# A change to a kernel

A Trainium2 kernel in raw Bass. Each change is traced through the code before it is run; then its result is given, and at the end why.

## The inputs

From the reference program:

~~~python
D_MODEL = 1024
BATCH = 1
SEQ = 512
DEPTH = 1
HEAD_DIM = 64
NSA_HEADS = 8
NSA_KV_GROUPS = 2
FOX_HEADS = 8
ROT_DIM = HEAD_DIM // 4
ROPE_THETA = 500000.0
CMP_BLOCK = 32
CMP_STRIDE = 16
SEL_BLOCK = 64
N_SEL = 8
WINDOW = 512
Q_BLOCK = 128
N_EXPERTS = 32
TOP_K = 4
D_FF = D_MODEL
SWIGLU_ALPHA = 1.702
SWIGLU_LIMIT = 7.0
MOE_BLOCK = 128
NORM_EPS = 1e-6
NEG = -1e30
FORCE_BONUS = 1e4
NSA_Q = NSA_HEADS * HEAD_DIM
NSA_KV = NSA_KV_GROUPS * HEAD_DIM
NSA_GATE = NSA_HEADS * 3
FOX_W = FOX_HEADS * HEAD_DIM
IN_SIZES = [NSA_Q, NSA_KV, NSA_KV, NSA_KV, NSA_KV, NSA_KV, NSA_KV, NSA_GATE, FOX_W, FOX_W, FOX_W, FOX_HEADS, D_MODEL, D_MODEL]
IN_COLS = sum(IN_SIZES)
IN_SPLITS = [int(v) for v in np.cumsum(IN_SIZES)[:-1]]
kernel_name = 'hybrid_nsa_fox_moe_block'
_drawn_inputs = setup_inputs
def setup_inputs(seed: int = 0) -> dict:
    key = jax.random.key(seed)
    ks = jax.random.split(key, 20)
    L, D, E, F = DEPTH, D_MODEL, N_EXPERTS, D_FF
    nrm = lambda k, shape: jax.random.normal(k, shape, jnp.float32)
    return {
        'x': nrm(ks[0], (BATCH, SEQ, D)),
        'positions': jax.random.randint(ks[1], (BATCH, 1), 0, 1024, jnp.int32) + jnp.arange(SEQ, dtype=jnp.int32)[None, :],
        'norm1_g': 1.0 + 0.02 * nrm(ks[2], (L, D)),
        'w_in': nrm(ks[3], (L, D, IN_COLS)) * D ** -0.5,
        'cmp_pos_emb': 0.1 * nrm(ks[4], (L, 2, CMP_BLOCK, HEAD_DIM)),
        'cmp_w1': nrm(ks[5], (L, 2, CMP_BLOCK * HEAD_DIM, HEAD_DIM)) * (CMP_BLOCK * HEAD_DIM) ** -0.5,
        'cmp_w2': nrm(ks[6], (L, 2, HEAD_DIM, HEAD_DIM)) * HEAD_DIM ** -0.5,
        'fox_f_bias': 2.0 + 0.5 * nrm(ks[7], (L, FOX_HEADS)),
        'w_proj_nsa': nrm(ks[8], (L, NSA_Q, D)) * NSA_Q ** -0.5,
        'w_proj_fox': nrm(ks[9], (L, FOX_W, D)) * FOX_W ** -0.5,
        'w_out': nrm(ks[10], (L, D, D)) * D ** -0.5,
        'norm2_g': 1.0 + 0.02 * nrm(ks[11], (L, D)),
        'router_w': nrm(ks[12], (L, D, E)) * D ** -0.5,
        'router_b': 0.01 * nrm(ks[13], (L, E)),
        'expert_w1': nrm(ks[14], (L, E, D, 2 * F)) * D ** -0.5,
        'expert_b1': 0.01 * nrm(ks[15], (L, E, 2 * F)),
        'expert_w2': nrm(ks[16], (L, E, F, D)) * F ** -0.5,
        'expert_b2': 0.01 * nrm(ks[17], (L, E, D)),
        'norm_f_g': 1.0 + 0.02 * nrm(ks[18], (D,)),
    }
def setup_inputs(seed=0):
    import zlib
    import numpy as np
    out = dict(_drawn_inputs(seed))
    spreads = {}
    factors = {'expert_b1': 8.0, 'expert_b2': 8.0, 'norm_f_g': 2.908}
    for name, (base, spread) in spreads.items():
        noise = np.random.default_rng([zlib.crc32(name.encode()), seed]).standard_normal(out[name].shape)
        drawn = base * np.exp(spread * noise) if base else spread * noise
        out[name] = __import__('jax').numpy.asarray(drawn.astype(out[name].dtype))
    for name, factor in factors.items():
        out[name] = (out[name] * factor).astype(out[name].dtype)
    return out
~~~

## The kernel

This version passes the check below. Parts that the changes do not touch are left out, as marked.

~~~python
from contextlib import ExitStack
import numpy as np
import concourse.bass as bass
from concourse import mybir
F32 = mybir.dt.float32
BF16 = mybir.dt.bfloat16
F16 = mybir.dt.float16
I32 = mybir.dt.int32
ALU = mybir.AluOpType
ACT = mybir.ActivationFunctionType
AX = mybir.AxisListType
P = 128
S = 512
D = 1024
NT = S // P
NK = D // P
DH = 64
NH = 8
G = 2
HPG = NH // G
CB, CS = 32, 16
NC = (S - CB) // CS + 1
ROT = DH // 4
E = 32
TOPK = 4
F = D
TG = 32
NG = 3
CAP = NG * TG
SLOTS = 576
MAX_EXTRA = (TOPK * S - 1) // (CAP + 1)
NX = 24
EPS = 1e-6
UNPLACED = 1024.0
HOT_PARTS = ((0, 4), (4, 16), (16, E))
NEG = -1e30
SCALE = DH ** -0.5
ALPHA, LIMIT = 1.702, 7.0
# ... lines 39 to 44 left out
P_LEN = 1280
PT_OFF = {0: 0, 1: 4, 3: 7, 2: 8}
# ... lines 47 to 54 left out
        self.eng, self.sem, self.n, self.turn = eng, sem, 0, 0
    def link(self, ins):
        ins.then_inc(self.sem, 1)
        self.n += 1
        self.eng.wait_ge(self.sem, self.turn + self.n)
# ... lines 60 to 73 left out
O_BANK, WORK = 6, 7
class Fills:
    def __init__(self, start, names, i=0):
        self.at = {n: start + k for k, n in enumerate(names)}
# ... lines 78 to 91 left out
def hybrid_block(nc, x, positions, norm1_g, w_in, cmp_pos_emb, cmp_w1, cmp_w2, fox_f_bias, w_proj_nsa,
                 w_proj_fox, w_out, norm2_g, router_w, router_b, expert_w1, expert_b1, expert_w2,
                 expert_b2, norm_f_g, rope_freqs, out):
    with ExitStack() as ctx:
        def sb(name, shape, dt=F32):
            return ctx.enter_context(nc.sbuf_tensor(name, shape, dt))
        def sem(name):
            return ctx.enter_context(nc.semaphore(name))
# ... lines 100 to 140 left out
        v_fox = sb("v_fox", [P, NT, P])
        pT = sb("pT", [P, 2, P_LEN])
# ... lines 143 to 146 left out
        mask = sb("mask", [P, S])
# ... lines 148 to 151 left out
        ident = sb("ident", [P, P])
# ... lines 153 to 162 left out
        lf = sb("lf", [P, 3, NT, NH])
        ones8, decay = oT_fox[0:NH, 0, :], oT_fox[0:NH, 1:3, :]
        pos_i = oT_fox[0:DH, 3, :].bitcast(I32)
        hid = pcT[:, :, :].rearrange("p a s -> p (a s)")[:, 0:3 * 2 * G * NC].rearrange(
# ... lines 167 to 170 left out
        ps = ctx.enter_context(nc.psum_tensor("ps", [P, 8, 512], F32))
        o_bank = ps[:, O_BANK, :]
        def work(b):
            return ps[:, b, :]
        def scores(h, t):
            bank, at = {3: (0, 0), 2: (1, 0), 0: (1, 384), 1: (2, 0)}[t]
# ... lines 177 to 190 left out
        dve_step = sem("dve_step")
# ... lines 192 to 200 left out
        sines = sem("sines")
# ... lines 202 to 213 stand in the diff
        scores_ready = sem("scores_ready")
# ... lines 215 to 220 left out
        pT_ready = sem("pT_ready")
        pT_free = sem("pT_free")
# ... lines 223 to 232 left out
        table_d = nc.dram_tensor("table", (S + 2, D), F32, kind="Internal").ap()
        y_d = nc.dram_tensor("y", (TOPK * S, D), F32, kind="Internal").ap()
        NOWHERE = TOPK * S
# ... lines 236 to 243 left out
        bias = pT_f[0:3 * E, 1024:1024 + 3 * D // 2].bitcast(BF16)
        b_cols = (slice(0, 2 * F), slice(2 * F, 3 * F))
        pick = pT_f[0:3 * E, 0:E * TG // 2].bitcast(BF16).rearrange("p (e m) -> p e m", e=E)
        pick_up, pick_down = (pT_f[0:3 * E, 512 + TG * n:512 + TG * (n + 1)].bitcast(BF16)
# ... lines 248 to 263 left out
        earlier, ones = (v_win[:, n, :].bitcast(F16)[:, 0:P] for n in range(2))
# ... lines 265 to 273 left out
        idx_x, idx_half, idx_quarter = (idx[:, E * n:E * n + E] for n in range(3))
# ... lines 275 to 278 left out
        row_of, row_pad = v_fox[0:CAP, 0, 0:E], v_fox[:, 0, E:3 * E]
# ... lines 280 to 287 left out
        xg = halves(oTn_f)
# ... lines 289 to 291 left out
        gt_b, up_b, sg_b, act_b = (v[:, 0:NG * 256].rearrange("p (g n) -> p g n", g=NG) for v in halves(mix_f))
# ... lines 293 to 295 left out
        hc_g, hc_u = ps[:, 0:NG, 0:256], ps[:, 0:NG, 256:512]
        y_ps = ps[:, 4:6, :].rearrange("p a b -> p (a b)")[:, 0:768]
        y_half = y_d.rearrange("a (h d) -> (a h) d", h=2)
        y_quarter = y_d.rearrange("a (h d) -> (a h) d", h=4)
        def turned_x2(u, c, end):
            return ps[:, 5 if u == 2 * NT - 1 and c >= 2 else u, c * P:end * P]
# ... lines 302 to 308 stand in the diff
        w_o_loaded = sem("w_o_loaded")
# ... lines 310 to 327 left out
        table_full = sem("table_full")
# ... lines 329 to 338 left out
        w1_used = sem("w1_used")
        w2_used = sem("w2_used")
        now_ready = sem("now_ready")
        xg_loaded = [sem("xg_loaded%d" % b) for b in range(2)]
        xT_full = sem("xT_full")
        xT_ready = sem("xT_ready")
        gt_ready = sem("gt_ready")
        hc_free = sem("hc_free")
# ... lines 347 to 357 left out
        ov_pe = sem("ov_pe")
# ... lines 359 to 365 left out
        ov_part = sem("ov_part")
        ov_done = sem("ov_done")
        glu_ready = sem("glu_ready")
        now_y_ready = sem("now_y_ready")
# ... lines 370 to 375 stand in the diff
            for t in range(NT):
# ... lines 377 to 389 left out
            def load_q(i):
                for a in range(G):
                    sp.dma_start(w_q[:, :, a * DH:(a + 1) * DH],
                                 w_in_v[:, :, bass.ds(C_Q + a * HPG * DH + i * DH, DH)]).then_inc(w_q_loaded, 16)
            def load_gate(c, b):
                for n, at in enumerate((C_GN, C_GF)):
                    sp.dma_start(w_gate[b][n], w_in_v[:, :, bass.ds(at + P * c, P)]).then_inc(w_gate_loaded[b], 16)
# ... lines 397 to 413 left out
            def load_fox(j, part):
                at = (C_FQ, C_FK, C_FV)[part]
# ... lines 416 to 462 left out
            def load_mix(c, b):
# ... lines 464 to 468 left out
                sp.dma_start(w["pf"][:, :, :], src[:, :, bass.ds(P * c, P)]).then_inc(s, 16)
# ... lines 470 to 479 left out
            for row in (0, S + 1):
                sp.dma_start(table_d[row:row + 1, :], zero_sb).then_inc(table_stored, 16)
# ... lines 482 to 494 left out
            def store_table(t):
                sp.wait_ge(x_normed, NT + t + 1)
                sp.dma_start(table_d[1 + t * P:1 + (t + 1) * P, :], xn2[:, t, :]).then_inc(table_stored, 16)
# ... lines 498 to 505 left out
            sp.wait_ge(out_full, 2 * NT)
# ... lines 507 to 512 stand in the diff
                for c in range(NK):
                    sp.wait_ge(w1_used, NK * (e - 1) + c + 1)
# ... lines 515 to 528 left out
            with sp.Fori(0, MAX_EXTRA) as o:
                with sp.If(total > o):
# ... lines 531 to 533 left out
                    sp.sem_inc(sp_took, 1)
                    sp.dma_start(over_f[0:CAP, 0:1], slots_d[bass.ds(first, CAP), :]).then_inc(ov_idx, 16)
                    for q in range(4):
                        part = slice(TG * q, TG * q + TG)
                        sp.dma_start(over_f[part, 1:2], slots_d[bass.ds(first + TG * (q // 2), TG), :]).then_inc(ov_idx, 16)
                        sp.dma_start(over_f[part, 2:3], slots_d[bass.ds(first + 2 * TG, TG), :]).then_inc(ov_idx, 16)
# ... lines 540 to 556 left out
        def _(pool):
            step = Steps(pool, pool_step)
            def take(semaphore, value):
                pool.wait_ge(semaphore, value)
                pool.sem_inc(pool_took, 1)
# ... lines 562 to 569 left out
            half = ROT // 2
# ... lines 571 to 631 left out
            for j in range(3):
                part = pick[E * j:E * (j + 1), :, :]
                pool.wait_ge(consts2, 6 + j)
                pool.affine_select(out=part, in_=part, compare_op=ALU.is_equal, fill=0.0, base=0,
                                   pattern=[[-1, E], [0, TG]], channel_multiplier=1).then_inc(consts2, 1)
# ... lines 637 to 642 stand in the diff
            def gathered(b):
                pool.indirect_dma_start(out=xg[b][0:CAP, :], out_offset=None, in_=table_d,
                                        in_offset=bass.IndirectOffsetOnAxis(ap=now_x[b][0:CAP, :], axis=0))\
                    .then_inc(xg_loaded[b], 16)
            def now_scatter(e, b):
                for cols, now in ((idx_half, now_half), (idx_quarter, now_quarter)):
                    col = cols[:, e:e + 1] if isinstance(e, int) else cols[:, bass.ds(e, 1)]
                    pool.tensor_copy(now[b], col).then_inc(now_y_ready, 1)
            def scattered(b):
                pool.indirect_dma_start(out=y_half, out_offset=bass.IndirectOffsetOnAxis(ap=now_half[b], axis=0),
                                        in_=yb[b][:, 0:512], in_offset=None, bounds_check=2 * NOWHERE - 1, oob_is_err=False)\
                    .then_inc(y_stored[b], 16)
                pool.indirect_dma_start(out=y_quarter, out_offset=bass.IndirectOffsetOnAxis(ap=now_quarter[b], axis=0),
                                        in_=yb[b][:, 512:768], in_offset=None, bounds_check=4 * NOWHERE - 1, oob_is_err=False)\
                    .then_inc(y_stored[b], 16)
# ... lines 658 to 667 stand in the diff
            for k in range(TOPK):
                pool.wait_ge(dest_ready, k + 1)
                for t in range(NT):
                    pool.indirect_dma_start(out=slots_d, out_offset=bass.IndirectOffsetOnAxis(
                        ap=dest_i[:, k, t:t + 1], axis=0), in_=slot_val[:, t, k:k + 1], in_offset=None)\
                        .then_inc(slots_stored, 16)
            pool.wait_ge(idx_ready, 4)
            def block(e, b, more, scatter):
                o = 1 - b
# ... lines 677 to 683 stand in the diff
                    take(y_ready, e)
                    picked(pick_down, e + 1, o, pick_down_ready)
                    now_scatter(e - 1, o)
                    take(now_y_ready, 2 * e)
# ... lines 688 to 706 left out
            pool.sem_inc(ov_over, 1)
            with pool.Fori(0, MAX_EXTRA) as o:
                with pool.If(total > o):
# ... lines 710 to 713 left out
                    pool.indirect_dma_start(out=xg[0][0:CAP, :], out_offset=None, in_=table_d,
                                            in_offset=bass.IndirectOffsetOnAxis(ap=now_x[0][0:CAP, :], axis=0))\
# ... lines 716 to 727 left out
        def _(act):
# ... lines 729 to 746 left out
            for c in range(0, NK, 2):
                b, n = pre("hT%d" % c)
                act.wait_ge(work_full[b], n + 1)
                act.activation(hT[:, c, :], work(b), ACT.Copy, scale=g1[:, c:c + 1]).then_inc(work_free[b], 1)
            for k, name in enumerate(("kc", "vc")):
                b, n = pre(name)
                act.wait_ge(work_full[b], n + 1)
                for g in range(G):
                    src = work(b)[g * DH:(g + 1) * DH, :]
                    act.activation(kv_c[0:DH, k, g, :], src, ACT.Copy).then_inc(act_step, 1)
                    last = act.activation(kv_c[DH:P, k, g, 0:S - 1], src[:, 1:S], ACT.Copy)
                last.then_inc(work_free[b], 1)
            for name, dst in (("ks", q_plain), ("kw", q_rope)):
                b, n = pre(name)
                act.wait_ge(work_full[b], n + 1)
                act.activation(dst[:, 0, :], work(b)[0:DH, :], ACT.Copy).then_inc(act_step, 1)
                act.activation(dst[:, 1, :], work(b)[DH:P, :], ACT.Copy).then_inc(work_free[b], 1)
                act.wait_ge(work_free[b], n + 1)
                act.sem_inc(raw_k_ready, 1)
# ... lines 766 to 769 left out
            for k in range(2):
# ... lines 771 to 773 left out
                act.activation(lf[:, 0, tt, :], src[:, :, N_VW - NH:], ACT.Copy).then_inc(act_step, 1)
                act.activation(v_win[:, tt, :], src[:, :, 0:P], ACT.Copy).then_inc(act_step, 1)
                act.activation(gates[:, :, tt].rearrange("p n t -> p t n"), src[:, :, P:N_VW - NH], ACT.Sigmoid)\
                   .then_inc(work_free[b], 1)
            def take_gate(fills, c, n, name):
                b, k = fills(name)
                dst = gate_raw[:, c, n, :] if isinstance(c, int) else \
                    gate_raw[:, bass.ds(c, 1), n, :].rearrange("p a s -> p (a s)")
                act.wait_ge(work_full[b], k + 1)
                act.activation(dst, work(b), ACT.Copy).then_inc(work_free[b], 1)
            def take_gates(c):
# ... lines 785 to 798 stand in the diff
                act.wait_ge(work_full[b], n + 1)
                act.activation(dst[0:DH, 0, :], work(b)[0:DH, :], ACT.Copy, scale=scale).then_inc(act_step, 1)
                act.activation(dst[0:DH, 1, :], work(b)[DH:P, :], ACT.Copy, scale=scale).then_inc(work_free[b], 1)
# ... lines 802 to 804 left out
            act.sem_inc(q_ready, 1)
            take_gates(3)
            def exps(u, h):
                act.wait_ge(max_ready, u + 1)
                for t in range(NT):
                    last = act.activation(probs[:, h, P_OFF[t]:P_OFF[t] + P * (t + 1)], scores(h, t), ACT.Exp,
                                          bias=ngm[:, h, t:t + 1], accum_out=sums[:, h, t:t + 1])
                    last.then_inc(probs_ready, 1)
            def norm(u, h):
                act.wait_ge(weights_ready, u + 1)
                for t in range(NT):
                    p = probs[:, h, P_OFF[t]:P_OFF[t] + P * (t + 1)]
                    act.activation(p, p, ACT.Copy, scale=wts[:, h, t:t + 1]).then_inc(normed, 1)
            act.sem_inc(half_free, 2)
            act.sem_inc(o_free, 1)
            def nsa(i, last):
                f = Fills(N_NSA_LAST, NSA_LAST) if last else Fills(N_NSA, NSA_BODY, i)
                act.wait_ge(cmp_shifted, i + 1)
                act.activation(pc[:, :, :, :], pc[:, :, :, :], ACT.Exp).then_inc(cmp_exp, 1)
# ... lines 824 to 830 left out
                if not last:
                    act.wait_ge(pool_rope, i + 3)
                    take_q(f, "q", q_plain, SCALE)
                    act.sem_inc(q_ready, 1)
# ... lines 835 to 863 left out
            def split_bias(c):
                if c == 1:
                    act.wait_ge(b_loaded, 32)
                    for n, cols in enumerate(b_cols):
                        act.activation(bias[0:E, cols], b_raw[n], ACT.Copy).then_inc(bias_hi, 1)
                elif c == 3:
                    for n in range(2):
                        act.wait_ge(bias_rest, n + 1)
                        act.activation(b_mid[n], b_raw[n], ACT.Copy).then_inc(bias_hi, 1)
                elif c == 5:
                    act.wait_ge(bias_hi, 4)
                    for n, cols in enumerate(b_cols):
                        act.activation(bias[E:2 * E, cols], b_mid[n], ACT.Copy).then_inc(bias_ready, 1)
                    for n, cols in enumerate(b_cols):
                        act.wait_ge(bias_rest, n + 3)
                        act.activation(bias[2 * E:3 * E, cols], b_raw[n], ACT.Copy).then_inc(bias_ready, 1)
# ... lines 880 to 884 left out
            for u in range(2 * NT):
                t, n = u // 2, u % 2
                half = slice(n * 512, (n + 1) * 512)
                act.wait_ge(x2_ready, u + 1)
                act.activation(junk, xs[:, t, half], ACT.Square, accum_out=ss_half[:, u:u + 1]).then_inc(squares, 1)
                act.wait_ge(x2T_full, u + 1)
                m = 4 if u < 2 * NT - 1 else 2
                act.activation(x2T[u % 2][:, 0:m, :], turned_x2(u, 0, m).rearrange("p (c m) -> p c m", c=m), ACT.Copy)\
                   .then_inc(x2T_ready, 1)
                if n:
                    act.wait_ge(mean_sq, NT + t + 1)
                    act.activation(tmp3[:, t:t + 1], ss2[:, t:t + 1], ACT.Sqrt).then_inc(root, 1)
                    act.wait_ge(rs2_ready, t + 1)
# ... lines 898 to 903 stand in the diff
            def take_y(e, b, k):
                act.wait_ge(w2_used, 4 * e + 4)
# ... lines 906 to 920 stand in the diff
            act.wait_ge(extra_ready, 1)
            for b in range(2):
                act.wait_ge(y_stored[b], 32 * E // 2)
            total = act.value_load(extra[0:1, 2 * NX:2 * NX + 1], min_val=0, max_val=MAX_EXTRA)
# ... lines 925 to 930 stand in the diff
                    act.wait_ge(ov_over, o + 1)
                    act.activation(yb[0], y_ps, ACT.Copy).then_inc(ov_act, 1)
# ... lines 933 to 938 left out
        def _(pe):
# ... lines 940 to 962 left out
            for name, at in (("kc", C_KC), ("vc", C_VC), ("ks", C_KS), ("kw", C_KW)):
                w, full = bank(pre, name)
                matmuls(w, small(at, P), lambda c: hT[:, c, :], NK).then_inc(full, 1)
# ... lines 966 to 1033 left out
            def valued(u, h, row, v, first, last):
                pe.wait_ge(pT_ready, 3 * u + 3)
                for n, kt in enumerate((0, 1, 2, 3)):
                    at = PT_OFF[kt] * P
                    ins = pe.matmul(o_bank[row:row + DH, kt * P:S], v(kt), pT[:, h, at:at + S - kt * P],
                                    start=(first and n == 0), stop=(last and n == 3))
                ins.then_inc(pT_free, 1)
# ... lines 1041 to 1122 left out
            def fox(j, last):
# ... lines 1124 to 1130 left out
                    project_fox_qk(f, 32 * j + 64)
                pe.wait_ge(o_free, PAIRS + j + 1)
# ... lines 1133 to 1139 stand in the diff
                fox(j, False)
            fox(PAIRS - 1, True)
# ... lines 1142 to 1144 left out
            pe.sem_inc(mix_used, 2)
            pe.sem_inc(mix_free, 2)
# ... lines 1147 to 1173 left out
            def count_earlier(t):
                pe.wait_ge(chosen_ready, t + 1)
                for r in range(t, NT + 1 if t == NT - 1 else t + 1):
                    last = min(r, NT - 1)
                    for s in range(last + 1):
                        ins = pe.matmul(routed(t, 1 + r - t), earlier if s == r else ones, chosen[:, s, :],
                                        start=(s == 0), stop=(s == last))
                ins.then_inc(pos_full, 1)
# ... lines 1182 to 1188 stand in the diff
                    ins = pe.matmul(table_of(e, e + 1), one_hot[:, e, :], value[:, t, e, :],
                                    start=False, stop=(t == NT - 1), skip_group_check=True)
                ins.then_inc(table_full, 1)
            for u in range(2 * NT):
                t, n = u // 2, u % 2
                for k in range(NK):
                    ins = pe.matmul(ps[:, u, :], mixT[:, k, t * P:(t + 1) * P], w_o[k][:, n * 512:(n + 1) * 512],
                                    start=(k == 0), stop=(k == NK - 1))
                    if k == NK - 1:
# ... lines 1198 to 1212 stand in the diff
            pe.wait_ge(rows_ready, 2)
            for at in range(2):
                for q in range(4):
                    g = q // 2 if at == 0 else 2
                    ins = pe.matmul(ps[TG * q:TG * q + TG, 3, at * E:(at + 1) * E], ident[0:CAP, TG * g:TG * g + TG], row_of,
                                    start=True, stop=True, tile_position=(0, TG * q))
            ins.then_inc(table_full, 1)
            pe.wait_ge(bias_ready, 4)
            pe.wait_ge(consts2, 9)
            def turned_x(b):
                for n in range(2):
                    for c in range(4):
                        ins = pe.transpose(ps[:, 6 + n, c * CAP:(c + 1) * CAP],
                                           xg[b][0:CAP, (4 * n + c) * P:(4 * n + c + 1) * P], ident[0:CAP, 0:CAP])
                    yield ins
            def turn_x(e, b, k):
                pe.wait_ge(xg_loaded[b], 16 * k + 16)
# ... lines 1230 to 1232 left out
                    ins.then_inc(xT_full, 1)
# ... lines 1234 to 1250 stand in the diff
                    n = q % 2
                    pe.matmul(ps[TG * q:TG * q + TG, 4, :], pick_down[:, b, :], bias[:, 2 * F + n * 512:2 * F + (n + 1) * 512],
                              start=True, stop=False, tile_position=(0, TG * q))
                for q in range(4):
                    pe.matmul(ps[TG * q:TG * q + TG, 5, 0:256], pick_down[:, b, :], bias[:, 2 * F + q * 256:2 * F + (q + 1) * 256],
                              start=True, stop=False, tile_position=(0, TG * q))
                for c in range(NK):
# ... lines 1258 to 1260 left out
                    for q in range(4):
                        at = h * D + (q % 2) * 512
                        pe.matmul(ps[TG * q:TG * q + TG, 4, :], gT[b][:, 2 * (q // 2) + h, TG * j:TG * j + TG],
                                  ring[:, NK + j, at:at + 512], start=False, stop=(c == NK - 1), tile_position=(0, TG * q))
                    for q in range(4):
                        at = h * D + q * 256
                        ins = pe.matmul(ps[TG * q:TG * q + TG, 5, 0:256], gT[b][:, 4 + h, TG * j:TG * j + TG],
                                        ring[:, NK + j, at:at + 256], start=False, stop=(c == NK - 1),
                                        tile_position=(0, TG * q))
# ... lines 1270 to 1280 left out
            def expert(e, b, k, more, before):
                pe.wait_ge(xT_ready, 2 * e + 2)
                if before:
                    pe.wait_ge(hc_free, e)
                pe.wait_ge(pick_up_ready, e + 1)
                up(b, lambda c: pe.wait_ge(slab_loaded[c], 16 * e + 16),
                   lambda c, ins: ins.then_inc(w1_used, 1))
# ... lines 1288 to 1330 left out
        def _(dve):
            step = Steps(dve, dve_step)
            def take(semaphore, value):
                dve.wait_ge(semaphore, value)
                dve.sem_inc(dve_took, 1)
            def mean_square(to, ss, eps):
                return dve.tensor_scalar(to, ss, 1.0 / D, eps, ALU.mult, ALU.add)
            def inverse_root(ss, r, t1, t2, count):
                dve.sem_inc(mean_sq, 1)
# ... lines 1340 to 1362 left out
            dve.sem_inc(angles, 1)
# ... lines 1364 to 1371 left out
                dve.wait_ge(work_free[b], n + 1)
# ... lines 1373 to 1382 stand in the diff
            b, n = pre("ffT")
# ... lines 1384 to 1402 left out
            for k, name in enumerate(("hk", "hv")):
# ... lines 1404 to 1406 left out
                z, t, a = (hid[:, m, k, :, :].rearrange("p g c -> p (g c)") for m in range(3))
                dve.tensor_scalar(z, work(b)[0:DH, 0:G * NC], hbias[:, k:k + 1], None, ALU.add).then_inc(work_free[b], 1)
                dve.wait_ge(work_free[b], n + 1)
# ... lines 1410 to 1418 stand in the diff
            dve.tensor_copy(kT_cmp[:, :, :], work(b)[0:DH, 0:G * NC].rearrange("p (g c) -> p g c", g=G))\
# ... lines 1420 to 1425 left out
            dve.sem_inc(cmp_ready, 2)
# ... lines 1427 to 1443 left out
            def take_pT(u, h):
                dve.wait_ge(pT_free, u + 1)
                at = 0
                for k, blocks in enumerate(PT_FILLS):
                    dve.wait_ge(turned_ready, 3 * u + k + 1)
                    m = len(blocks) * P
                    dve.tensor_copy(pT[:, h, at:at + m], ps[:, 3 * h + k, 0:m]).then_inc(pT_ready, 1)
                    at += m
                dve.wait_ge(pT_ready, 3 * u + 3)
                dve.sem_inc(half_free, 1)
# ... lines 1454 to 1551 left out
            def rooted(t):
# ... lines 1553 to 1558 left out
                dve.sem_inc(rs2_ready, 1)
            def choose(t):
                one = slice(t, t + 1)
                dve.wait_ge(logits_full, t + 1)
                step.link(dve.scalar_tensor_tensor(logit[:, t, :], routed(t, 0), rs2[:, one], r_bias,
                                                   ALU.mult, ALU.add))
                step.link(dve.max(top8[:, t, :], logit[:, t, :]))
                fourth = top8[:, t, TOPK - 1:TOPK]
                step.link(dve.tensor_scalar(over[:, t, :], logit[:, t, :], fourth, None, ALU.is_gt))
                step.link(dve.tensor_scalar(tied[:, t, :], logit[:, t, :], fourth, None, ALU.is_equal))
                step.link(dve.tensor_reduce(n_over[:, one], over[:, t, :], AX.X, ALU.add))
                step.link(dve.tensor_tensor_scan(run[:, t, :], one_e, tied[:, t, :], n_over[:, one], ALU.mult, ALU.add))
                step.link(dve.scalar_tensor_tensor(tied[:, t, :], run[:, t, :], float(TOPK), tied[:, t, :], ALU.is_le, ALU.mult))
                dve.tensor_tensor(chosen[:, t, :], over[:, t, :], tied[:, t, :], ALU.add).then_inc(chosen_ready, 1)
                dve.wait_ge(chosen_ready, t + 1)
                step.link(dve.tensor_tensor_scan(value[:, t, :, 1], one_e, chosen[:, t, :], tok4[:, one], ALU.mult, ALU.add))
# ... lines 1575 to 1578 left out
            def mark(t, part):
                first, end = HOT_PARTS[part] if t == NT - 1 else (0, E)
                wide = [P, end - first, CAP]
                dve.tensor_tensor(one_hot[:, first:end, :], slot_no.unsqueeze(1).broadcast_to(wide),
                                  placed_at[:, t, first:end].unsqueeze(2).broadcast_to(wide), ALU.is_equal).then_inc(hot_ready, 1)
            def take_table(part):
                first, end = ((0, HOT_PARTS[0][1]), (HOT_PARTS[0][1], E))[part]
                dve.wait_ge(table_full, NT if part == 0 else NT + 2)
                from_, rows = table_of(first, end), row_of[:, first:end]
                dve.tensor_copy(idx_x[0:CAP, first:end], from_[:, 0:2 * (end - first):2]).then_inc(idx_ready, 1)
                dve.tensor_copy(rows, from_[:, 1:2 * (end - first):2]).then_inc(rows_ready, 1)
            add_x(0)
            add_x(1)
            for t in range(NT):
                if t == NT - 1:
                    u = 2 * NT - 1
                    dve.wait_ge(x2T_full, u + 1)
# ... lines 1596 to 1604 stand in the diff
                mark(t, 0)
# ... lines 1606 to 1611 stand in the diff
            take_table(1)
            def slot_rows(to_half, to_quarter, halves_, quarters_, signal):
                dve.tensor_scalar(to_half, halves_, 2.0, half_of, ALU.mult, ALU.add).then_inc(signal, 1)
                dve.tensor_scalar(to_quarter, quarters_, 4.0, quarter_of, ALU.mult, ALU.add).then_inc(signal, 1)
            def each(v):
                return v.unsqueeze(2).broadcast_to([P, NT, E])
            def along(v):
                return v.unsqueeze(1).broadcast_to([P, NT, E])
            def after_first():
                dve.wait_ge(table_full, NT + 3)
                step.link(dve.tensor_scalar(row_pad, ps[:, 3, 0:2 * E], 0.5, float(NOWHERE + 1), ALU.is_lt, ALU.mult))
                step.link(dve.tensor_tensor(row_pad, row_pad, ps[:, 3, 0:2 * E], ALU.add))
                slot_rows(idx_half, idx_quarter, row_pad[:, 0:E], row_pad[:, E:2 * E], idx_ready)
                step.link(dve.scalar_tensor_tensor(dest, chosen, UNPLACED, placed_at, ALU.mult, ALU.add))
                step.link(dve.tensor_tensor(dest, dest, along(e_base), ALU.add))
                for t in range(NT):
                    step.link(dve.tensor_tensor_scan(rank[:, t, :], one_e, chosen[:, t, :], 0.0, ALU.mult, ALU.add))
                for k in range(TOPK):
                    step.link(dve.scalar_tensor_tensor(hot, rank, float(k + 1), chosen, ALU.is_equal, ALU.mult))
# ... lines 1631 to 1648 left out
                wide = [1, NX, E]
# ... lines 1650 to 1659 left out
            def scaled(b, n, signal):
                dve.tensor_tensor(xT[b][:, 4 * n:4 * n + 4, :], ps[:, 6 + n, 0:4 * CAP].rearrange("p (c m) -> p c m", c=4),
                                  g2[:, 4 * n:4 * n + 4].unsqueeze(2).broadcast_to([P, 4, CAP]), ALU.mult).then_inc(signal, 1)
            def take_x(e, b):
# ... lines 1664 to 1682 stand in the diff
                    dve.tensor_copy(gT[b][:, NG * n:NG * n + NG, :].rearrange("p c m -> p (c m)"), ps[:, 6 + n, 0:NG * P])\
# ... lines 1684 to 1695 left out
            with dve.Fori(0, MAX_EXTRA) as o:
                with dve.If(total > o):
                    take(ov_over, o + 1)
                    dve.wait_ge(ov_idx, 144 * o + 144)
                    dve.tensor_scalar(now_x[0][0:CAP, :], over_f[0:CAP, 0:1], 3.0, None, ALU.add).then_inc(ov_now, 1)
                    slot_rows(now_half[0], now_quarter[0], over_f[:, 1:2], over_f[:, 2:3], ov_now)
                    dve.wait_ge(ov_now, 4 * o + 3)
                    dve.tensor_scalar(now_x[0][0:CAP, :], now_x[0][0:CAP, :], 2, None, ALU.logical_shift_right)\
                        .then_inc(ov_now, 1)
# ... lines 1705 to 1726 stand in the diff
                for k in range(TOPK):
# ... lines 1728 to 1762 left out
~~~

## The check

Each version is built for the chip and then run in the instruction-level simulator with its race detector on. The run must end, and the outputs must be finite and agree with the reference within bounds. A version can fail by a data race, a semaphore race, a deadlock, NaN or inf, wrong values, a read of memory that it has not written, or a refusal by the build. The simulator fills memory that was never written with NaN and refuses most reads of bytes that still belong to an earlier tile.

## Change 1, to the kernel above

~~~diff
--- before.py
+++ after.py
@@ -202,12 +202,10 @@
         raw_k_ready = sem("raw_k_ready")
         pool_rope = sem("pool_rope")
         rope_done = sem("rope_done")
-        lf_abs = sem("lf_abs")
-        lf_ln = sem("lf_ln")
+        arg_ready = sem("arg_ready")
+        func_ready = sem("func_ready")
         lf_ready = sem("lf_ready")
         decay_ready = sem("decay_ready")
-        hid_in = sem("hid_in")
-        hid_tanh = sem("hid_tanh")
         hid_ready = sem("hid_ready")
         cmp_ready = sem("cmp_ready")
         q_ready = sem("q_ready")
@@ -302,7 +300,8 @@
         def routed(t, n):
             return ps[:, 2 * t, n * E:(n + 1) * E]
         def table_of(e, end):
-            return ps[0:CAP, 3 if end <= HOT_PARTS[0][1] else 1, 2 * e:2 * end]
+            return ps[0:CAP, 0 if end <= HOT_PARTS[0][1] else 1, 2 * e:2 * end]
+        b_up = mask[:, :]
         def up_slab(c, j):
             return ring[:, c, :].rearrange("p (n j m) -> p n j m", n=2, j=4)[:, :, j, :]
         w_mix_loaded = [sem("w_mix_loaded%d" % b) for b in range(2)]
@@ -370,6 +369,7 @@
         pick_up_ready = sem("pick_up_ready")
         pick_down_ready = sem("pick_down_ready")
         ov_pick = sem("ov_pick")
+        b_up_ready = sem("b_up_ready")
         block = ctx.enter_context(nc.Block())
         @block.sync
         def _(sp):
@@ -507,6 +507,8 @@
             for c in range(6, NK):
                 load_slab(0, c)
             store_table(NT - 1)
+            for b in range(2):
+                sp.wait_ge(xg_loaded[b], 16)
             for c in range(NK, 12):
                 load_slab(0, c)
             def load_w1(e):
@@ -637,6 +639,10 @@
             pool.wait_ge(consts2, 9)
             pool.wait_ge(idx_ready, 1)
             pool.wait_ge(table_stored, 16 * (NT + 3))
+            for b in range(2):
+                pool.indirect_dma_start(out=xg[b][0:CAP, :], out_offset=None, in_=table_d,
+                                        in_offset=bass.IndirectOffsetOnAxis(ap=idx_x[0:CAP, b:b + 1], axis=0))\
+                    .then_inc(xg_loaded[b], 16)
             def now_gather(e, b):
                 col = idx_x[:, e:e + 1] if isinstance(e, int) else idx_x[:, bass.ds(e, 1)]
                 pool.tensor_copy(now_x[b][0:CAP, :], col[0:CAP, :]).then_inc(now_ready, 1)
@@ -658,10 +664,6 @@
             def picked(to, e, b, signal):
                 row = pick[:, e, :] if isinstance(e, int) else pick[:, bass.ds(e, 1), :].rearrange("p a m -> p (a m)")
                 pool.tensor_copy(to[:, b, :], row).then_inc(signal, 1)
-            for b in range(2):
-                now_gather(b, b)
-                pool.wait_ge(now_ready, b + 1)
-                gathered(b)
             picked(pick_up, 0, 0, pick_up_ready)
             for b in range(2):
                 picked(pick_down, b, b, pick_down_ready)
@@ -677,7 +679,7 @@
                 take(xT_full, 2 * e + 2)
                 if more:
                     now_gather(e + 2, b)
-                    take(now_ready, e + 3)
+                    take(now_ready, e + 1)
                     gathered(b)
                 picked(pick_up, e + 1, o, pick_up_ready)
                 if scatter:
@@ -785,14 +787,14 @@
                 take_gate(pre, c, 0, "gn%d" % c)
                 take_gate(pre, c, 1, "gf%d" % c)
             take_gates(0)
-            act.wait_ge(lf_abs, 1)
-            act.activation(lf[:, 1, :, :], lf[:, 1, :, :], ACT.Exp, scale=-1.0).then_inc(lf_ln, 1)
-            act.wait_ge(lf_abs, 2)
-            act.activation(lf[:, 1, :, :], lf[:, 1, :, :], ACT.Ln).then_inc(lf_ln, 1)
+            act.wait_ge(arg_ready, 1)
+            act.activation(lf[:, 1, :, :], lf[:, 1, :, :], ACT.Exp, scale=-1.0).then_inc(func_ready, 1)
+            act.wait_ge(arg_ready, 2)
+            act.activation(lf[:, 1, :, :], lf[:, 1, :, :], ACT.Ln).then_inc(func_ready, 1)
             take_gates(1)
             for k in range(2):
-                act.wait_ge(hid_in, k + 1)
-                act.activation(hid[:, 1, k, :, :], hid[:, 1, k, :, :], ACT.Tanh).then_inc(hid_tanh, 1)
+                act.wait_ge(arg_ready, k + 3)
+                act.activation(hid[:, 1, k, :, :], hid[:, 1, k, :, :], ACT.Tanh).then_inc(func_ready, 1)
             take_gates(2)
             def take_q(fills, name, dst, scale):
                 b, n = fills(name)
@@ -898,6 +900,9 @@
                     act.activation(xn2[:, t, :], xs[:, t, :], ACT.Copy, scale=rs2[:, t:t + 1]).then_inc(x_normed, 1)
             act.wait_ge(shifted, 1)
             act.activation(expd, expd, ACT.Exp).then_inc(expd_ready, 1)
+            def take_b_up(e):
+                act.wait_ge(w1_used, NK * e + 1)
+                act.activation(b_up, ps[:, NG, :], ACT.Copy).then_inc(b_up_ready, 1)
             def sigmoid(e):
                 act.wait_ge(gt_ready, e + 1)
                 act.activation(sg_b, gt_b, ACT.Sigmoid, scale=ALPHA).then_inc(sg_ready, 1)
@@ -906,15 +911,17 @@
                 if not (isinstance(k, int) and k == 0):
                     act.wait_ge(y_stored[b], 32 * k)
                 act.activation(yb[b], y_ps, ACT.Copy).then_inc(y_ready, 1)
-            sigmoid(0)
-            sigmoid(1)
-            take_y(0, 0, 0)
-            sigmoid(2)
-            take_y(1, 1, 0)
+            for e in range(3):
+                take_b_up(e)
+                sigmoid(e)
+                if e:
+                    take_y(e - 1, e - 1, 0)
             with act.Fori(0, (E - 4) // 2) as i:
                 for b in range(2):
+                    take_b_up(2 * i + b + 3)
                     sigmoid(2 * i + b + 3)
                     take_y(2 * i + b + 2, b, i + 1)
+            take_b_up(E - 1)
             sigmoid(E - 1)
             take_y(E - 2, 0, E // 2 - 1)
             take_y(E - 1, 1, E // 2 - 1)
@@ -925,6 +932,8 @@
             act.sem_inc(ov_act, 2)
             with act.Fori(0, MAX_EXTRA) as o:
                 with act.If(total > o):
+                    act.wait_ge(ov_pe, 4 * o + 2)
+                    act.activation(b_up, ps[:, NG, :], ACT.Copy).then_inc(b_up_ready, 1)
                     act.wait_ge(ov_dve, 4 * o + 2)
                     act.activation(sg_b, gt_b, ACT.Sigmoid, scale=ALPHA).then_inc(ov_act, 1)
                     act.wait_ge(ov_pe, 4 * o + 4)
@@ -1133,7 +1142,14 @@
                 pe.wait_ge(fox_v_ready, 2 * j + 2)
                 for h in range(2):
                     turned(u + h, h)
-                    valued(u + h, h, h * DH, lambda kt: v_fox[:, kt, h * DH:(h + 1) * DH], True, True)
+                pe.wait_ge(pT_ready, 3 * u + 6)
+                for kt in range(NT):
+                    at = PT_OFF[kt] * P
+                    for h in range(2):
+                        ins = pe.matmul(o_bank[h * DH:(h + 1) * DH, kt * P:S], v_fox[:, kt, h * DH:(h + 1) * DH],
+                                        pT[:, h, at:at + S - kt * P], start=(kt == 0), stop=(kt == NT - 1))
+                        if kt == NT - 1:
+                            ins.then_inc(pT_free, 1)
                 if not last:
                     project_fox_v(f, 16 * j + 32)
             with pe.Fori(0, PAIRS - 1) as j:
@@ -1182,7 +1198,7 @@
             def fill_table(t, part):
                 pe.wait_ge(hot_ready, t + part + 1)
                 if t == 0:
-                    for bank_ in (1, 3):
+                    for bank_ in range(2):
                         pe.matmul(ps[0:CAP, bank_, 0:2 * E], one_hot[:, 0, :], no_value, start=True, stop=False,
                                   skip_group_check=True)
                 for e in range(*(HOT_PARTS[part] if t == NT - 1 else (0, E))):
@@ -1198,15 +1214,14 @@
                         ins.then_inc(out_full, 1)
                     if u and k == 1:
                         turn_x2(u - 1)
+                    if u >= 3 and n and k == 1:
+                        count_earlier(t - 1)
                     if u and k == 4:
                         route(u - 1)
-                    if u >= 3 and n and k == 5:
-                        count_earlier(u // 2 - 1)
-                    if u >= 4 and not n and k == 5:
-                        fill_table(u // 2 - 2, 0)
+                    if u >= 3 and n and k == 6:
+                        fill_table(t - 1, 0)
             turn_x2(2 * NT - 1)
             route(2 * NT - 1)
-            fill_table(NT - 2, 0)
             count_earlier(NT - 1)
             for part in range(len(HOT_PARTS)):
                 fill_table(NT - 1, part)
@@ -1234,17 +1249,16 @@
             def wide(c):
                 return c.rearrange("p (n m) -> p n m", n=2)
             def up(b, loaded, used):
-                for g in range(NG):
-                    for j in range(4):
-                        cols = bias[:, 0:2 * F].rearrange("p (n j m) -> p n j m", n=2, j=4)[:, :, j, :]
-                        pe.matmul(wide(ps[TG * j:TG * j + TG, g, :]), pick_up[:, b, :], cols, start=True, stop=False,
-                                  tile_position=(0, TG * j))
+                for j in range(4):
+                    cols = bias[:, 0:2 * F].rearrange("p (n j m) -> p n j m", n=2, j=4)[:, :, j, :]
+                    pe.matmul(wide(ps[TG * j:TG * j + TG, NG, :]), pick_up[:, b, :], cols, start=True, stop=True,
+                              tile_position=(0, TG * j))
                 for c in range(NK):
                     loaded(c)
                     for g in range(NG):
                         for j in range(4):
                             ins = pe.matmul(wide(ps[TG * j:TG * j + TG, g, :]), xT[b][:, c, TG * g:TG * g + TG], up_slab(c, j),
-                                            start=False, stop=(c == NK - 1), tile_position=(0, TG * j))
+                                            start=(c == 0), stop=(c == NK - 1), tile_position=(0, TG * j))
                     used(c, ins)
             def down(b, loaded, used):
                 for q in range(4):
@@ -1373,10 +1387,10 @@
             step.link(dve.tensor_tensor(lf[:, 0, :, :], lf[:, 0, :, :],
                                         f_bias[:, :].unsqueeze(1).broadcast_to([P, NT, NH]), ALU.add))
             dve.scalar_tensor_tensor(lf[:, 1, :, :], lf[:, 0, :, :], -1.0, lf[:, 0, :, :], ALU.mult, ALU.max)\
-               .then_inc(lf_abs, 1)
-            dve.wait_ge(lf_ln, 1)
-            dve.tensor_scalar(lf[:, 1, :, :], lf[:, 1, :, :], 1.0, None, ALU.add).then_inc(lf_abs, 1)
-            dve.wait_ge(lf_ln, 2)
+               .then_inc(arg_ready, 1)
+            dve.wait_ge(func_ready, 1)
+            dve.tensor_scalar(lf[:, 1, :, :], lf[:, 1, :, :], 1.0, None, ALU.add).then_inc(arg_ready, 1)
+            dve.wait_ge(func_ready, 2)
             dve.scalar_tensor_tensor(lf[:, 2, :, :], lf[:, 0, :, :], 0.0, lf[:, 1, :, :], ALU.min, ALU.subtract)\
                .then_inc(lf_ready, 1)
             dve.wait_ge(consts, 6)
@@ -1410,9 +1424,9 @@
                 step.link(dve.tensor_tensor(t, z, z, ALU.mult))
                 c1 = float(np.sqrt(2 / np.pi))
                 step.link(dve.tensor_scalar(t, t, 0.044715 * c1, c1, ALU.mult, ALU.add))
-                dve.tensor_tensor(t, t, z, ALU.mult).then_inc(hid_in, 1)
+                dve.tensor_tensor(t, t, z, ALU.mult).then_inc(arg_ready, 1)
                 step.link(dve.tensor_scalar(a, z, 0.5, None, ALU.mult))
-                dve.wait_ge(hid_tanh, k + 1)
+                dve.wait_ge(func_ready, k + 3)
                 dve.scalar_tensor_tensor(z, t, 1.0, a, ALU.add, ALU.mult).then_inc(hid_ready, 1)
             b, n = pre("kcmp")
             dve.wait_ge(work_full[b], n + 1)
@@ -1596,9 +1610,9 @@
                     dve.tensor_copy(x2T[u % 2][:, 2:4, :], turned_x2(u, 2, 4).rearrange("p (c m) -> p c m", c=2))\
                        .then_inc(x2T_ready, 1)
                 rooted(t)
+                choose(t)
                 if t < NT - 1:
                     add_x(2 * t + 2)
-                choose(t)
                 place(t)
                 if t:
                     dve.wait_ge(table_full, t)
@@ -1606,6 +1620,8 @@
                 if t < NT - 1:
                     add_x(2 * t + 3)
             take_table(0)
+            for b in range(2):
+                dve.wait_ge(xg_loaded[b], 16)
             mark(NT - 1, 1)
             mark(NT - 1, 2)
             step.link(dve.tensor_copy(count[0:1, :], routed(NT - 1, 2)[0:1, :]))
@@ -1664,19 +1680,28 @@
                 for n in range(2):
                     dve.wait_ge(xT_full, 2 * e + n + 1)
                     scaled(b, n, xT_ready)
-            def clip():
-                yield dve.tensor_scalar(gt_b, hc_g, LIMIT, None, ALU.min)
-                yield dve.tensor_scalar(up_b, hc_u, LIMIT, -LIMIT, ALU.min, ALU.max)
+            def biased(to, half, n):
+                return dve.tensor_tensor(to, half, b_up[:, 256 * n:256 * n + 256].unsqueeze(1).broadcast_to([P, NG, 256]), ALU.add)
+            def clip_gate():
+                return dve.tensor_scalar(gt_b, gt_b, LIMIT, None, ALU.min)
+            def clip_up():
+                return dve.tensor_scalar(up_b, up_b, LIMIT, -LIMIT, ALU.min, ALU.max)
             def expert(e, b, more):
                 dve.wait_ge(w1_used, NK * e + NK)
-                for ins, signal in zip(clip(), (gt_ready, hc_free)):
-                    ins.then_inc(signal, 1)
+                dve.wait_ge(b_up_ready, e + 1)
+                biased(gt_b, hc_g, 0).then_inc(glu_ready, 1)
+                dve.wait_ge(glu_ready, 4 * e + 1)
+                clip_gate().then_inc(gt_ready, 1)
+                biased(up_b, hc_u, 1).then_inc(glu_ready, 1)
+                dve.wait_ge(glu_ready, 4 * e + 2)
+                clip_up().then_inc(glu_ready, 1)
+                dve.wait_ge(glu_ready, 4 * e + 3)
+                dve.sem_inc(hc_free, 1)
                 if more:
                     take_x(e + 1, 1 - b)
                 dve.wait_ge(sg_ready, e + 1)
                 dve.tensor_tensor(sg_b, sg_b, gt_b, ALU.mult).then_inc(glu_ready, 1)
-                dve.wait_ge(glu_ready, e + 1)
-                dve.wait_ge(hc_free, e + 1)
+                dve.wait_ge(glu_ready, 4 * e + 4)
                 dve.scalar_tensor_tensor(act_b, up_b, 1.0, sg_b, ALU.add, ALU.mult).then_inc(act_ready, 1)
                 for n in range(2):
                     dve.wait_ge(gT_full, 2 * e + n + 1)
@@ -1705,22 +1730,26 @@
                     dve.wait_ge(ov_pe, 4 * o + 1)
                     for n in range(2):
                         scaled(0, n, ov_part)
-                    dve.wait_ge(ov_part, 7 * o + 2)
+                    dve.wait_ge(ov_part, 9 * o + 2)
                     dve.sem_inc(ov_dve, 1)
                     dve.wait_ge(ov_pe, 4 * o + 2)
-                    for ins in clip():
-                        ins.then_inc(ov_part, 1)
-                    dve.wait_ge(ov_part, 7 * o + 4)
+                    dve.wait_ge(b_up_ready, E + o + 1)
+                    for n, (to, half) in enumerate(((gt_b, hc_g), (up_b, hc_u))):
+                        biased(to, half, n).then_inc(ov_part, 1)
+                    dve.wait_ge(ov_part, 9 * o + 4)
+                    clip_gate().then_inc(ov_part, 1)
+                    clip_up().then_inc(ov_part, 1)
+                    dve.wait_ge(ov_part, 9 * o + 6)
                     dve.sem_inc(ov_dve, 1)
                     dve.wait_ge(ov_act, 2 * o + 3)
                     dve.tensor_tensor(sg_b, sg_b, gt_b, ALU.mult).then_inc(ov_part, 1)
-                    dve.wait_ge(ov_part, 7 * o + 5)
+                    dve.wait_ge(ov_part, 9 * o + 7)
                     dve.scalar_tensor_tensor(act_b, up_b, 1.0, sg_b, ALU.add, ALU.mult).then_inc(ov_dve, 1)
                     dve.wait_ge(ov_pe, 4 * o + 3)
                     for n in range(2):
                         dve.tensor_copy(gT[0][:, NG * n:NG * n + NG, :].rearrange("p c m -> p (c m)"), ps[:, 6 + n, 0:NG * P])\
                             .then_inc(ov_part, 1)
-                    dve.wait_ge(ov_part, 7 * o + 7)
+                    dve.wait_ge(ov_part, 9 * o + 9)
                     dve.sem_inc(ov_dve, 1)
             def summed(t):
                 dve.wait_ge(rows_loaded[t], 32)
~~~

### Trace

1. Hunks in order.
   - Semaphores: `lf_abs`/`hid_in` become `arg_ready`, `lf_ln`/`hid_tanh` become `func_ready`, and `b_up_ready` is new.
   - `table_of` moves its first part from bank 3 to bank 0. `b_up` aliases `mask` ([P,512] F32).
   - SP and DVE wait on `xg_loaded[b]` at 16.
   - Pool gathers blocks 0 and 1 straight from `idx_x`, and `now_ready` targets drop by 2.
   - ACT gains `take_b_up`, also in the overflow loop.
   - PE interleaves the two fox value products by `kt`.
   - `fill_table` initialises banks 0 and 1, and routing runs earlier.
   - `up` puts the bias once in bank `NG` = 3; the slab products start at c == 0.
   - DVE runs `choose` before `add_x(2t+2)`, adds the bias, and counts `glu_ready` by 4 and `ov_part` by 9.

2. Merged semaphores. DVE raises `arg_ready` to 1, waits for `func_ready` 1, raises 2, waits for 2. The hid trips raise 3 and 4 and wait for 3 and 4. ACT waits 1, 2, then `k + 3` = 3, 4. Each DVE increment follows the preceding answer, so no wait is met by the wrong one.

3. Fox values. At u both `turned` calls come first. Does `take_pT(u+1)` stall for `pT_free` u+2? With two free halves at the start the count after earlier pairs is u+2, which suffices; the initial increment is left out, but `pT` has two halves. PE waits `3 * u + 6`, covering both. Output rows 0–63 and 64–127 are separate quadrants. The Trainium skill's PSUM page scopes a start flag to the written quadrants, so h=1's start does not clear h=0's bits. Each h increments at its own last matmul.

4. Routing order. At u=2, k=4 `route(1)` completes token tile 0. DVE runs `choose(0)`, then `add_x(2)` once bank 2 is full. At u=3, k=1 PE turns x2 piece 2 and runs `count_earlier(0)`; `chosen_ready` is already 1 by DVE order. DVE then does place(0) and mark(0), so `hot_ready` 1 arrives for `fill_table(0, 0)` at k=6. `add_x(3)` comes later and needs only the end of u=3. At u=5 the same holds with t-1 = 1, where mark(1) waits `table_full` 1, given at u=3. At u=7 tile 2 is handled; after the loop come `route(7)`, `count_earlier(3)` and three parts. No cycle appears.

5. Table banks. At u=3 bank 3 is an open projection, so the table could not begin there. Bank 0 held `routed(0, 0)` and `routed(0, 1)`; choose(0) and place(0) have consumed them before mark(0). Bank 1's transpose was copied before `route(1)`. Later turns go to banks 2 to 7 or 5, and counts to 2, 4 and 6. `take_table(0)` reads bank 0 columns 0:8 and `take_table(1)` reads bank 1. PE waits `rows_ready` 2 before going on to experts, so overwriting banks 0 and 1 is ordered.

6. First gathers. `idx_ready` 1 covers columns 0:4 of `idx_x`; the later write is columns 4:32. The gathers need the table stores, issued before SP's new wait. DVE's new wait follows `take_table(0)`, so nothing circles. Block 0 makes `now_ready` 1 and takes `e + 1` = 1; block 29 makes 30. The second gather on a slot follows `xT_full`, itself after PE waited for 16 there. These counts hold.

7. Bias copy. ACT waits `NK * e + 1`. Matmuls complete in program order, so the four bank-3 matmuls precede the first slab signal. ACT reads bank 3 while PE continues in banks 0 to 2. The next bias write waits `hc_free` e, which DVE gives after `b_up_ready` and both biased reads. The same wait protects `b_up` itself. Calls: e = 0..2, loop 3..30, then 31, making 32 = E; overflow waits E+o+1. `mask`'s other late uses are left out.

8. Clip arithmetic. Per expert `glu_ready` goes 4e+1 (gate bias), 4e+2 (up bias), 4e+3 (up clip), 4e+4 (product). Each in-place read waits for its writer. Overflow goes 2, 4, 6, 7, 9. Each biased add has one PSUM input and one SBUF input, which is legal. Columns 0:256 and 256:512 match `hc_g` and `hc_u`.

9. Other owners of bank 3. After `rows_ready` PE writes the slot-row tables to `ps[TG * q:TG * q + TG, 3, at * E:(at + 1) * E]` and signals `table_full` NT+3 = 7. DVE reads them in `after_first`: `tensor_scalar(row_pad, ps[:, 3, 0:2 * E], ...)` and again in the following add. In the old `up`, PE wrote only banks 0 to 2, so this read could overlap expert 0.

10. Does anything now order these reads before expert 0's bias write to `ps[..., NG, :]`? PE waits `xT_ready` 2, `pick_up_ready` 1 and bias/consts signals; `before` is presumably false for e=0, and even `hc_free` 0 orders nothing. `pick_up_ready` 1 comes from Pool before its `dest_ready` waits, so it does not follow `after_first`. Only `xT_ready` could close it, if `after_first()` were called before `take_x(0, 0)`. The call is in left-out lines. It is a function defined before `take_x` and `expert` and named as work after the first block's step, which suggests a call after `take_x(0, 0)` or after expert 0. In either place PE may write bank 3 all over all quadrants while DVE has yet to read it. PE and DVE on one bank and quadrant is a collision by the Trainium skill's PSUM page, and the slot rows could be replaced by bias values.

11. Is there another wait on PE? The printed part of `expert` shows none on `idx_ready` or `dest_ready`. The overflow passes come long after, so they do not matter.

12. Weighing. Counts, routing order, fox interleave and bias handoff close. What remains is the reuse of bank 3, whose older reader in `after_first` has no printed line ordering it before expert 0's bias matmuls. The call position is unseen, so a pass stays possible if it precedes `take_x(0, 0)`. The forecast is a data race on PSUM bank 3 between PE's first bias write and DVE's row-table read.

Verdict before the run: it fails with a data race (chance of passing: 42 in 100).

### Result

The version failed with a data race.

~~~text
PsumBankConflict: PSUM bank conflict (core 0): PE WRITE(ps) and the earlier DVE READ(ps) both use PSUM bank 3, partitions 0-31, and nothing orders them: the earlier instruction is DVE instruction #576 and engine PE is only synchronized with DVE instructions through #575.
Prior Instruction I-5477 : DVE TensorScalarPtr wait:S[table_full]>=7 out=[dt.float32@v_fox_set+32:[[512, 128], [1, 64]]] in=[dt.float32@ps_set+1536:[[4096, 128], [1, 64]], 0.5, 2049] op0=AluOpType.is_lt reverse0=False op1=AluOpType.mult reverse1=False apply_transpose=False is_tensor_scalar_addr=False is_scalar_tensor_tensor=False is_tensor_tensor_scan=False negate_second_output=False  update:S[dve_step]++1
Current Instruction I-2885 :  PE Matmult wait:S[pick_up_ready]>=1 out=[dt.float32@ps_set+1536:[[4096, 32], [1, 512]]] in=[dt.bfloat16@pT_set+2048:[[5120, 96], [1024, 2], [1, 256]], dt.bfloat16@pT_set+1024:[[5120, 96], [1, 32]]] start_tensor_calc=True stop_tensor_calc=True tile_size=(128, 32) tile_position=(0, 0) 
~~~

## Trying a fix

Step 10 found this: I-2885, waiting on `pick_up_ready` 1, writes bank 3, while DVE #576 (I-5477), `row_pad`'s first read, lies past PE's #575. PE must follow both reads; `idx_ready` 4 does. Waiting before expert 0's `turn_x` would likely deadlock, so `expert` takes it.

~~~diff
--- before.py
+++ after.py
@@ -1298,4 +1298,5 @@
                     pe.wait_ge(hc_free, e)
                 pe.wait_ge(pick_up_ready, e + 1)
+                pe.wait_ge(idx_ready, 4)
                 up(b, lambda c: pe.wait_ge(slab_loaded[c], 16 * e + 16),
                    lambda c, ins: ins.then_inc(w1_used, 1))
~~~

The third and fourth `idx_ready` increments come from `slot_rows`, after `step.link` has waited for both bank 3 reads, so PE's bias write then follows them. Those reads need `table_full` 7 and the `xT_full` of expert 0's `turn_x`, both given by PE before this wait, so no cycle should form. Later experts find the count met. The remaining risk is a hidden fault, such as another late user of `mask`, or an unseen wait in left-out lines. A pass is more likely than not. Chance of passing: 79 in 100.

The patched version passed the check.

The run confirms that the wait orders PE's bias write after both bank 3 reads, without deadlock; the patched version was not run on a chip. It cures the fault and keeps the whole change, but expert 0's `up` no longer overlaps the row reads and `slot_rows`. Count 3 would suffice by the printed lines, and later experts find the count already met. The deadlock remark about `turn_x` was not tested, but the first message supports it: the row reads come after `take_x(0, 0)`, which waits for the `xT_full` that `turn_x` gives.

## Why change 1 failed

The deciding rule is that two engines on one PSUM bank and quadrant must be ordered, whichever bytes each touches; it comes from the Trainium skill's PSUM page. Before the change `up` wrote only banks 0 to 2, and that separation protected the row reads. By that page a chip would raise `PSUM_COLLISION` on overlap and may return wrong data. A bias write that lands first would also overwrite the row numbers.

The trace in hindsight. The forecast was right. Steps 9 and 10 decided it: the older bank 3 reader in `after_first`, and no wait on PE that follows it.

Step 10 rested on the left-out call of `after_first()` and on `before` being "presumably false for e=0". The message settles both the missing order and the place of the call: PE has waited for `xT_ready` 2 before I-2885, yet it is synchronized with DVE only through #575, so #576 comes after the increments of `take_x(0, 0)`. Step 3 left an initial `pT_free` increment unseen, and step 7 left `mask`'s other uses open. The patched version keeps both pieces of code, and its run shows no fault there. No second fault showed.

To carry over. When a change gives PSUM data a new bank, list every access by another engine to the same bank and quadrants, reads and writes, one-time setup included. For each, find the wait, direct or through a chain of waits, that orders it against the new access.
